# A change to a kernel

A Trainium2 kernel in raw Bass. Each change is traced through the code before it is run; then its result is given, and at the end why.

## The inputs

From the reference program:

~~~python
D_MODEL = 1024
BATCH = 1
SEQ = 256
DEPTH = 2
CHUNK = 64
D_MIX = D_MODEL
D_A = 3 * D_MIX // 8
A_BLOCK_DIM = 64
A_BLOCKS = D_A // A_BLOCK_DIM
CONV_WIDTH = 4
RG_C = 8.0
B_HEAD_DIM = 64
D_B = 3 * D_MIX // 8
B_HEADS = D_B // B_HEAD_DIM
Q_BLOCK = 128
D_C = D_MIX - D_A - D_B
C_GROUP = 16
C_GROUPS = D_C // C_GROUP
C_STATE = 64
N_IN = 2 * D_A + 3 * D_B + B_HEADS + D_C
D_FF = 2816
ALPHA = (2 * DEPTH) ** 0.25
BETA = (8 * DEPTH) ** -0.25
LN_EPS = 1e-5
RMS_EPS = 1e-6
kernel_name = "hybrid_rglru_fox_s5_macaron_deepnorm"
~~~

The reference program's inputs, by name, type and shape:

~~~text
x: float32 [1, 256, 1024]
ffn1_w_gate: float32 [2, 1024, 2816]
ffn1_w_up: float32 [2, 1024, 2816]
ffn1_w_down: float32 [2, 2816, 1024]
ln1_g: float32 [2, 1024]
ln1_b: float32 [2, 1024]
w_in: float32 [2, 1024, 2182]
conv_w: float32 [2, 4, 384]
conv_b: float32 [2, 384]
rg_w_a: float32 [2, 6, 64, 64]
rg_b_a: float32 [2, 384]
rg_w_x: float32 [2, 6, 64, 64]
rg_b_x: float32 [2, 384]
rg_lambda: float32 [2, 384]
fox_b_f: float32 [2, 6]
s5_a_re: float32 [2, 16, 64]
s5_a_im: float32 [2, 16, 64]
s5_log_dt: float32 [2, 16]
s5_b_re: float32 [2, 16, 64, 16]
s5_b_im: float32 [2, 16, 64, 16]
s5_c_re: float32 [2, 16, 16, 64]
s5_c_im: float32 [2, 16, 16, 64]
s5_d: float32 [2, 256]
s5_w_glu: float32 [2, 256, 256]
mix_norm_g: float32 [2, 1024]
w_out: float32 [2, 1024, 1024]
ln2_g: float32 [2, 1024]
ln2_b: float32 [2, 1024]
ffn2_w_gate: float32 [2, 1024, 2816]
ffn2_w_up: float32 [2, 1024, 2816]
ffn2_w_down: float32 [2, 2816, 1024]
ln3_g: float32 [2, 1024]
ln3_b: float32 [2, 1024]
~~~

## The kernel

This version passes the check below. Parts that the changes do not touch are left out, as marked.

~~~python
from contextlib import ExitStack
from collections import namedtuple
import math
import concourse.bass as bass
from concourse import mybir
ALU = mybir.AluOpType
ACT = mybir.ActivationFunctionType
F32 = mybir.dt.float32
F32R = mybir.dt.float32r
I32 = mybir.dt.int32
P = 128
DEPTH, SEQ, DM, DFF = 2, 256, 1024, 2816
KD = DM // P
# ... lines 14 to 17 left out
CGROUP, CSTATE = 16, 64
S5_TILES = (DC // CGROUP) * CSTATE // P
BLK = 4
NBLK = SEQ // BLK
CH = 2 * CGROUP
# ... lines 23 to 25 left out
PC = 256
PAIRS = DFF // PC
# ... lines 28 to 35 left out
def gate_pos(f, q):
    return FFN_BASE[f] + (0 if q == 0 else 3 * q - 1 if q < PAIRS - 1 else 3 * q - 2)
def up_pos(f, q):
    return gate_pos(f, q) + 1
def down_pos(f, q):
    return FFN_BASE[f] + (3 * q + 4 if q < PAIRS - 3 else FFN_N - PAIRS + q)
# ... lines 42 to 63 left out
TAB_C = 4
TAB_B = TAB_C + 4 + 9 + 18
TAB_CPOW = TAB_B + 24
# ... lines 67 to 72 stand in the diff
XTOK_SCALED = (2, 8, 14)
XTOK_AFFINE = (6, 12)
def trunk(nc, x, w, out):
    ctx = ExitStack()
    with ctx:
        ctx.enter_context(nc.allow_non_contiguous_dma(reason="small parameters"))
        def sb(name, shape, dt=F32):
            return ctx.enter_context(nc.sbuf_tensor(name, shape, dt))
        def shared(plain, rounded, shape):
            with nc.sbuf_tensor(plain, shape, F32) as first:
                pass
# ... lines 84 to 91 stand in the diff
        lngb = sb("lngb", [P, 2, DM])
        act_hi = sb("act_hi", [P, ACT_TILES, SEQ], F32R)
        act_lo = sb("act_lo", [P, ACT_TILES, SEQ], F32R)
# ... lines 95 to 113 left out
        cpow = sb("cpow", [P, 2, S5_TILES, BLK + 1, CH])
        kst = sb("kst", [P, S5_TILES, BLK * CH])
# ... lines 116 to 139 left out
        silu = gs[:, :, :].rearrange("p a n -> p (a n)")
        hid = uT[:, :, :].rearrange("p a n -> p (a n)")
# ... lines 142 to 144 left out
        bpow = mixbuf[:, 0:8, :].rearrange("p a n -> p (a n)").rearrange("p (r i n) -> p r i n", r=2, i=S5_TILES)
        bst = rgbuf[:, 0:8, :].rearrange("p a n -> p (a n)").rearrange("p (r i n) -> p r i n", r=2, i=S5_TILES)
        wp = fx[:, :, :, :].rearrange("p a t n -> p (a t n)")[:, 0:40].rearrange("p (a n) -> p a n", a=5)
        gflat = gin[:, :, :].rearrange("p a n -> p (a n)")
        cexp = gflat[:, 0:512].rearrange("p (a b c n) -> p a b c n", a=2, b=2, c=2)
# ... lines 150 to 155 left out
        ksb = xn[0:CH, 1, :].rearrange("p (i n) -> p i n", i=S5_TILES)
# ... lines 157 to 179 left out
        banks = ctx.enter_context(nc.psum_tensor("bank", [P, 8, 512], F32))
        bank = [banks[:, i, :] for i in range(8)]
        def sem(name):
            return ctx.enter_context(nc.semaphore(name))
        x_loaded = [sem(f"x_loaded{t}") for t in range(TT)]
        const_pool = sem("const_pool")
# ... lines 186 to 191 stand in the diff
        params_loaded = sem("params_loaded")
        x0_transposed = sem("x0_transposed")
        x_in_hi = sem("x_in_hi")
        x_in_lo = sem("x_in_lo")
        rows_final = sem("rows_final")
        c_turned = sem("c_turned")
        cpow_ready = sem("cpow_ready")
        b_turned = sem("b_turned")
        bst_ready = sem("bst_ready")
        k_summed = sem("k_summed")
        k_evac = sem("k_evac")
# ... lines 203 to 216 left out
        par_ready = sem("par_ready")
# ... lines 218 to 228 left out
        Layer = namedtuple("Layer", (
            "par_v", "par_a", "tab_step", "tok_ready", "hid_turned", "silu_done", "hid_done", "hid_hi", "hid_lo", "y_ready", "ln_v", "mv_ready", "std_ready", "xn_ready",
# ... lines 231 to 233 left out
            "f_v", "f_a",             "c_loaded", "s_ready", "l_done", "nmx_done", "p_done", "rrec_done", "pn_done", "pt_ready", "pt_evac",
            "pv_done", "ob_evac", "o_hi", "o_lo", "o_sq", "ss_ready", "gstd_done", "grstd_done", "proj_ready",
            "proj_evac"))
# ... lines 237 to 242 stand in the diff
        up_w = [w[f"ffn{f}_w_up"].rearrange("l (k p) (j n) -> l j p k n", p=P, n=PC) for f in (1, 2)]
        down_w = [w[f"ffn{f}_w_down"].rearrange("l (j k p) n -> l j p k n", p=P, k=2) for f in (1, 2)]
        win = w["w_in"].rearrange("l (k p) n -> l p k n", p=P)
# ... lines 246 to 250 left out
        def last_rows_read(engine, L, n, t, half):
            if (n, t) == (2, 1):
                engine.wait_ge(x_in_lo, L * 4 + 4 + 2)
            elif n or t:
# ... lines 255 to 273 left out
        def _(sp):
            rows_in = x[0].rearrange("(t p) n -> p t n", p=P)
            first = piece(raw, 0, 8, PC)
            for t in range(TT):
                sp.dma_start(xtok[:, t, :], rows_in[:, t, :]).then_inc(x_loaded[t], 16)
                sp.dma_start(first[:, 4 * t:4 * t + 4, :], gate_w[0][0, 0][:, 4 * t:4 * t + 4, :])\
                    .then_inc(raw_loaded[0] if t else half_loaded, 16)
            def load(n, src, k, width, cols=slice(None)):
                if n >= RING:
                    sp.wait_ge(pieces_used, n - RING + 1)
                sp.dma_start(piece(raw, n, k, width)[:, :, cols], src).then_inc(raw_loaded[slot(n)], 16)
            def small(L):
# ... lines 286 to 288 left out
                todo = [(dtrow[96:104, :], w["s5_log_dt"].rearrange("l (t g) -> l t g", g=2)[L]),
                        (dd[0:CH, :], w["s5_d"].rearrange("l (i p) -> l p i", p=CH)[L])]
                for name, key in rows.items():
# ... lines 292 to 294 left out
                    elif key in ("s5_a_re", "s5_a_im"):
# ... lines 296 to 310 left out
            def ffn(L, f):
                base = L * LAYER_N
                todo = small(L) if f == 0 else []
                def some_params(n):
                    if todo and L == 0:
                        sp.wait_ge(const_pool, 11)
                    for dst, src in todo[:n]:
                        sp.dma_start(dst, src).then_inc(params_loaded, 16)
                    del todo[:n]
                def gate(q):
                    load(base + gate_pos(f, q), gate_w[f][L, q], 8, PC)
                def up(q):
                    load(base + up_pos(f, q), up_w[f][L, q], 8, PC)
# ... lines 324 to 365 left out
        def _(pool):
# ... lines 367 to 391 left out
            for L in range(DEPTH):
# ... lines 393 to 433 left out
                def tab(ins, settle=True):
                    tabs[0] += 1
                    ins.then_inc(ly.tab_step, 1)
                    if settle:
                        pool.wait_ge(ly.tab_step, tabs[0])
# ... lines 439 to 478 left out
                pool.wait_ge(cpow_ready, 2 * L + 2)
# ... lines 480 to 495 left out
                while n < NBLK:
# ... lines 497 to 504 left out
                    tab(pool.tensor_tensor(st[:, :, n:2 * n], st[:, :, n:2 * n], t1, ALU.add))
# ... lines 506 to 518 left out
                def squares(g, src, n):
                    for t in range(n):
                        if g == 1:
                            pool.wait_ge(ly.rg_v, RG_V_GATED + t)
                        elif g == 2:
# ... lines 524 to 544 left out
        def _(act):
            A = nc.scalar
            def split_hi(n, cols=slice(None)):
                act.wait_ge(raw_loaded[slot(n)], loaded(n))
                A.activation(piece(whi, n, 8, PC)[:, :, cols], piece(raw, n, 8, PC)[:, :, cols], ACT.Copy).then_inc(hi_done, 1)
            act.wait_ge(const_pool, 11)
            A.activation(std[:, 0:1], eps[:, 0:1], ACT.Silu).then_inc(table_loaded, 1)
            for e in range(4):
                act.wait_ge(x0_transposed, e + 1)
                A.activation(xT_hi[:, 4 * (e % 2):4 * (e % 2) + 4, (e // 2) * P:(e // 2 + 1) * P],
                             bank[X_BANKS[e]][:, :].rearrange("p (a n) -> p a n", a=4), ACT.Copy).then_inc(x_in_hi, 1)
                if e == 1:
                    act.wait_ge(half_loaded, 16)
                    A.activation(whi[:, 0, 0:4 * PC], raw[:, 0, 0:4 * PC], ACT.Copy).then_inc(half_hi, 1)
            act.wait_ge(raw_loaded[0], 16)
            A.activation(whi[:, 0, 4 * PC:], raw[:, 0, 4 * PC:], ACT.Copy).then_inc(hi_done, 1)
            for L in range(DEPTH):
                ly, prev = of_layer[L], of_layer[L - 1] if L else None
                base = L * LAYER_N
                def ahead(n):
                    if n < DEPTH * LAYER_N:
                        split_hi(n)
                def silu_rows(f, t):
                    if t == 0:
                        act.wait_ge(ly.tok_ready, 2 * f + 1)
                    else:
                        act.wait_ge(pieces_used, used(L, gate_pos(f, 0)))
# ... lines 572 to 579 stand in the diff
                        src = bank[7][:, :]
                    else:
                        act.wait_ge(ly.hid_done, silu_count(f, q))
                        src = hid
                    if 2 <= q < PAIRS - 1:
# ... lines 585 to 590 stand in the diff
                    silu_rows(f, 1)
                    ahead(base + up_pos(f, 1))
                    ahead(base + down_pos(f, 0))
                    hidden_hi(f, 0)
# ... lines 595 to 624 stand in the diff
                        split_hi(base + FFN_N + 1, slice(0, VT_W))
                    else:
                        ahead(base + LAYER_N + 1)
# ... lines 628 to 644 stand in the diff
                        A.activation(kst[b * CH:(b + 1) * CH, :, b * CH:], ksb[:, :, 0:(BLK - b) * CH], ACT.Copy)\
                            .then_inc(kst_ready, 1)
                def par_fn(need, out, in_, fn, **kw):
                    act.wait_ge(ly.par_v, need)
                    A.activation(out, in_, fn, **kw).then_inc(ly.par_a, 1)
                def exponentials():
                    act.wait_ge(par_ready, L + 1)
# ... lines 652 to 660 left out
                def layer_norm(n):
# ... lines 662 to 666 left out
                    for t in range(TT):
# ... lines 668 to 676 left out
                        A.activation(xT_hi[:, 0:4, t * P:(t + 1) * P], xT_f[:, 0, :, :], ACT.Copy)\
# ... lines 678 to 684 left out
                def z_wait(e):
                    if e % 2 == 0:
                        act.wait_ge(ly.z_half, e // 2 + 1)
                    else:
                        act.wait_ge(pieces_used, used(L, MIX_BASE + e // 2))
                def evac(e, dst, fn=ACT.Copy, **kw):
                    z_wait(e)
                    A.activation(dst, bank[z_bank(e)][:, 0:SEQ], fn, **kw).then_inc(ly.z_evac, 1)
                def blocks_in():
                    z_wait(5)
                    src = bank[z_bank(4)].rearrange("p (q j s) -> p q j s", q=2, s=BLK)
                    for i in range(4):
                        for b in range(BLK):
                            A.activation(u4[b * CH:(b + 1) * CH, i::4, 1:], src[i * CH:(i + 1) * CH, :, :, b], ACT.Copy)\
# ... lines 699 to 702 left out
                def query_out(e, p):
                    z_wait(e)
                    act.wait_ge(q_ones, L + 1)
                    for h in (2 * p, 2 * p + 1):
                        ins = A.activation(qpad(h)[head_rows(h), :], bank[z_bank(e)][head_rows(h), 0:SEQ], ACT.Copy,
                                           scale=HD ** -0.5)
                    ins.then_inc(ly.z_evac, 1)
                def key_out(e, p):
                    z_wait(e)
                    for h in (2 * p, 2 * p + 1):
                        ins = A.activation(kpad[head_rows(h), h, :], bank[z_bank(e)][head_rows(h), 0:SEQ], ACT.Copy)
                    ins.then_inc(ly.z_evac, 1)
                def values_out(t):
                    z_wait(t)
                    A.activation(vv[:, t, 0:PC], bank[2 * t][:, 0:PC], ACT.Copy).then_inc(ly.z_evac, 1)
                    z_wait(2 + t)
                    A.activation(flog[:, t, :], bank[2 * t + 1][:, DB - PC:VT_W], ACT.Copy).then_inc(f_evac, 1)
                    A.activation(vv[:, t, PC:], bank[2 * t + 1][:, 0:DB - PC], ACT.Copy).then_inc(ly.z_evac, 1)
# ... lines 721 to 734 left out
                def out_hi(tile, src):
                    if tile >= ACT_TILES:
                        act.wait_ge(ly.ob_evac, tile - ACT_TILES + 1)
                    if tile > ACT_TILES:
                        act.wait_ge(pieces_used, used(L, MIX_BASE + 9))
# ... lines 740 to 742 left out
                    A.activation(out_tile(tile)[0], src, ACT.Copy, scale=prow("mix_g", g)).then_inc(ly.o_hi, 1)
# ... lines 744 to 753 left out
                def attn_turn(h):
# ... lines 755 to 757 left out
                    A.activation(probT[h % 2], bank[4][:, 0:384], ACT.Copy).then_inc(ly.pt_evac, 1)
                def attn_out(p):
                    act.wait_ge(ly.pv_done, 2 * p + 2)
                    A.activation(head_out(p), bank[5][:, 0:SEQ], ACT.Copy).then_inc(ly.ob_evac, 1)
# ... lines 762 to 781 left out
                A.activation(crow[0:HEADS, :], bank[4][0:HEADS, 0:SEQ], ACT.Copy, scale=-1.0).then_inc(c_evac, 1)
# ... lines 783 to 848 left out
        def _(vec):
# ... lines 850 to 855 left out
            V.tensor_scalar(oddg[:, 0:1], oddg[:, 1:2], -1.0, 1.0, ALU.mult, ALU.add).then_inc(const_vec, 1)
            for e in range(4):
                vec.wait_ge(x_in_hi, e + 1)
                dst = (slice(None), slice(4 * (e % 2), 4 * (e % 2) + 4), slice((e // 2) * P, (e // 2 + 1) * P))
                V.tensor_tensor(xT_lo[dst], bank[X_BANKS[e]][:, :].rearrange("p (a n) -> p a n", a=4),
                                xT_hi[dst].bitcast(F32), ALU.subtract).then_inc(x_in_lo, 1)
# ... lines 862 to 872 left out
            for L in range(DEPTH):
                ly, prev = of_layer[L], of_layer[L - 1] if L else None
                base = L * LAYER_N
                def ahead(n):
                    if n < DEPTH * LAYER_N:
                        split_lo(n)
                def hidden_rows(f, t):
                    vec.wait_ge(ly.silu_done, f * (PAIRS + 1) + t + 1)
                    if f:
                        vec.wait_ge(ly.hid_lo, PAIRS)
                    elif L:
                        vec.wait_ge(prev.hid_lo, 2 * PAIRS)
                    if t == 0:
                        vec.wait_ge(ly.tok_ready, 2 * f + 2)
                    else:
                        vec.wait_ge(pieces_used, used(L, up_pos(f, 0)))
                    cols = slice(t * PC, (t + 1) * PC)
# ... lines 890 to 901 stand in the diff
                    src = bank[7][:, :] if q == 0 else hid
                    V.tensor_tensor(lo, src.rearrange("p (a n) -> p a n", a=2), hi.bitcast(F32), ALU.subtract)\
                        .then_inc(ly.hid_lo, 1)
                def ffn(f):
                    hidden_rows(f, 0)
                    ahead(base + gate_pos(f, 1))
                    ahead(base + up_pos(f, 1))
                    hidden_rows(f, 1)
                    ahead(base + down_pos(f, 0))
                    hidden_lo(f, 0)
                    for q in range(1, PAIRS - 2):
                        if q == 1 and f == 0:
# ... lines 914 to 936 stand in the diff
                    hidden_lo(f, PAIRS - 1)
                    ahead(base + FFN_BASE[f] + FFN_N)
                ln = [0]
# ... lines 940 to 947 left out
                def log1p_argument(run, e, t, z, z2, acc):
                    run(V.tensor_scalar(t, e, 2.0, None, ALU.add))
# ... lines 950 to 953 left out
                def log1p_series(run, z, z2, acc):
                    for k in (13, 11, 9, 7, 5, 3):
                        run(V.scalar_tensor_tensor(acc, acc, 1.0 / k, z2, ALU.add, ALU.mult))
                    run(V.scalar_tensor_tensor(acc, acc, 1.0, z, ALU.add, ALU.mult))
# ... lines 958 to 966 left out
                def skip_terms():
                    at = lambda ap: ap.rearrange("p (i o) -> p i o", i=1).to_broadcast([CH, S5_TILES, CH])
                    V.tensor_tensor(dgd[0:CH, :, :], at(ident[0:CH, 0:CH]),
                                    dd[0:CH, :].rearrange("p (i o) -> p i o", o=1).to_broadcast([CH, S5_TILES, CH]),
                                    ALU.mult).then_inc(ly.dgd_ready, 1)
                    vec.wait_ge(ly.dgd_ready, 1)
                    vec.wait_ge(k_evac, 2 * L + 2)
                    V.tensor_tensor(ksb[:, :, 0:CH], ksb[:, :, 0:CH], dgd[0:CH, :, :], ALU.add).then_inc(k_diag, 1)
                def angles():
                    vec.wait_ge(par_turned, L + 1)
                    V.tensor_copy(par[:, 0:NPAR], bank[5][:, 0:NPAR]).then_inc(par_ready, 1)
                    vec.wait_ge(par_ready, L + 1)
# ... lines 979 to 982 left out
                    step(V.tensor_scalar(q(5), q(2), 1.0 / (2 * math.pi), big, ALU.mult, ALU.add))
                    step(V.tensor_scalar(q(5), q(5), -big, None, ALU.add))
# ... lines 985 to 987 left out
                    for c in (c1, c2, c3):
                        step(V.scalar_tensor_tensor(q(2), q(5), -c, q(2), ALU.mult, ALU.add))
# ... lines 990 to 992 left out
                    step(V.tensor_scalar(q(7), q(7), -1.0, math.pi / 2, ALU.mult, ALU.add))
                    assert pv[0] == PAR_V_ANGLE, pv
                def softplus():
# ... lines 996 to 999 left out
                    step(V.tensor_tensor(r(6), r(6), r(2), ALU.add))
                    step(V.tensor_scalar(r(13), r(6), RG_C, None, ALU.mult))
                    step(V.tensor_scalar(r(14), r(6), -RG_C, None, ALU.mult))
                def input_scales():
                    vec.wait_ge(ly.par_a, 7)
                    step(V.scalar_tensor_tensor(q(12), q(8), -2.0, q(8), ALU.mult, ALU.mult))
                    step(V.tensor_scalar(q(10), q(12), 1.0, None, ALU.add))
                    step(V.scalar_tensor_tensor(q(11), q(8), 2.0, q(9), ALU.mult, ALU.mult))
                    step(V.scalar_tensor_tensor(q(13), q(3), 1.0, q(4), ALU.add, ALU.mult))
                    step(V.tensor_tensor(q(13), q(13), q(10), ALU.mult))
                    step(V.tensor_tensor(q(13), q(13), q(12), ALU.add))
# ... lines 1011 to 1029 left out
                def proj_add(g, qs):
# ... lines 1031 to 1033 left out
                    for q in qs:
# ... lines 1035 to 1038 left out
                        else:
                            vec.wait_ge(pieces_used, used(L, MIX_BASE + (9 if g == 0 else 12)))
                        xs = xtok[:, q // 2, (q % 2) * 512:(q % 2 + 1) * 512]
                        V.scalar_tensor_tensor(xs, bank[proj_bank(g, q)][:, :], grstd[:, g, q // 2:q // 2 + 1], xs,
                                               ALU.mult, ALU.add).then_inc(ly.proj_evac, 1)
                def layer_norm(n):
                    g0, b0 = LN_NAMES[n] + "_g", LN_NAMES[n] + "_b"
                    f = n // 2
                    def residual(t, h):
# ... lines 1048 to 1051 left out
                        else:
                            if (t, h) < (1, 1):
                                vec.wait_ge(ly.y_ready, 3 * f + 2 * t + h + 1)
                            else:
                                vec.wait_ge(pieces_used, used(L, FFN_BASE[f] + FFN_N - 1))
# ... lines 1057 to 1077 left out
                    def finish(t):
# ... lines 1079 to 1087 left out
                        for h in range(2):
                            cols = slice(h * 512, (h + 1) * 512)
                            V.scalar_tensor_tensor(xtok[:, t, cols], xn[:, t, cols], rstd[:, t:t + 1],
                                                   lngb[:, 1, cols], ALU.mult, ALU.add).then_inc(out_ready, 1)
# ... lines 1092 to 1102 left out
                    if n == 0:
                        vec.wait_ge(ly.tab_step, TAB_DONE)
# ... lines 1105 to 1136 left out
                def conv(f):
                    for k in range(1, 4):
# ... lines 1139 to 1142 left out
                        V.scalar_tensor_tensor(xa[:, f, :], ax[:, f, k:k + SEQ], prow("conv_w", 3 * k + f),
                                               xa[:, f, :], ALU.mult, ALU.add).then_inc(ly.conv_step, 1)
# ... lines 1145 to 1155 left out
                def s5_turn_back():
                    vec.wait_ge(s_summed, L + 1)
                    vec.wait_ge(ly.tab_step, TAB_DONE)
# ... lines 1159 to 1222 left out
                def blocks_out():
                    vec.wait_ge(y_gelu, L + 1)
                    src = gin[:, 0, :].rearrange("p (q i j) -> p q i j", q=2, i=4)
                    dst = gs[:, :, :].rearrange("p q (j s) -> p q j s", s=BLK)
# ... lines 1227 to 1244 left out
                def out_lo(tile, src):
                    vec.wait_ge(ly.o_hi, tile + 1)
                    g = {0: 6, 1: 7}.get(tile, tile - 2)
                    hi, lo = out_tile(tile)
# ... lines 1249 to 1314 left out
        def _(pe):
            T = nc.tensor
            def mm3(out, a_hi, a_lo, b_hi, b_lo, first, last):
                T.matmul(out, a_hi, b_hi, start=first, stop=False)
                T.matmul(out, a_hi, b_lo, start=False, stop=False)
                return T.matmul(out, a_lo, b_hi, start=False, stop=last)
            def turn(dst, src):
                return T.transpose(dst, src, ident[:, :])
            pe.wait_ge(const_pool, 14)
            for t in range(TT):
                pe.wait_ge(x_loaded[t], 16)
                for b in range(2):
                    for k in range(4):
                        ins = turn(bank[X_BANKS[2 * t + b]][:, k * P:(k + 1) * P], xtok[:, t, (4 * b + k) * P:(4 * b + k + 1) * P])
                    ins.then_inc(x0_transposed, 1)
# ... lines 1330 to 1343 stand in the diff
                        pe.wait_ge(half_lo, 1)
                    else:
                        pe.wait_ge(lo_done, n + 1)
                    hi, lo = piece(whi, n, 8, PC), piece(wlo, n, 8, PC)
                    tok = slice(t * P, (t + 1) * P)
                    for k in part:
                        if (n, t, k) == (0, 0, 4):
                            pe.wait_ge(lo_done, 1)
                        ins = mm3(bank[bnk][:, 0:PC], xT_hi[:, k, tok], xT_lo[:, k, tok], hi[:, k, :], lo[:, k, :],
                                  k == 0, k == KD - 1)
                    return ins
                def first_pair(f):
                    g, u = base + gate_pos(f, 0), base + up_pos(f, 0)
# ... lines 1357 to 1363 left out
                    if L == 0 and f == 0:
                        rows_ready(1)
                        rows(g, 1, TOK_BANKS[1][0]).then_inc(pieces_used, 1)
                        rows(u, 0, TOK_BANKS[0][1]).then_inc(ly.tok_ready, 1)
                    else:
                        rows(u, 0, TOK_BANKS[0][1], range(0, KD // 2))
# ... lines 1370 to 1373 left out
                        rows(u, 0, TOK_BANKS[0][1], range(KD // 2, KD)).then_inc(ly.tok_ready, 1)
                        rows_ready(1)
                        rows(g, 1, TOK_BANKS[1][0]).then_inc(pieces_used, 1)
                    rows(u, 1, TOK_BANKS[1][1]).then_inc(pieces_used, 1)
                def turn_hidden(f):
                    pe.wait_ge(ly.hid_done, f * (PAIRS + 1) + 2)
                    for t in range(TT):
                        for ft in range(2):
                            ins = turn(bank[7][:, ft * SEQ + t * P:ft * SEQ + (t + 1) * P],
# ... lines 1383 to 1393 stand in the diff
                    pe.wait_ge(lo_done, n + 1)
                    for t in range(TT):
                        for h in range(2):
                            ins = down_rows(f, q, t, h)
                    ins.then_inc(pieces_used, 1)
                def down_rows(f, q, t, h):
                    n = base + down_pos(f, q)
                    hi, lo = piece(whi, n, 2, DM), piece(wlo, n, 2, DM)
                    a_hi, a_lo = hid_tiles(q)
                    tok, col = slice(t * P, (t + 1) * P), slice(h * 512, (h + 1) * 512)
                    for k in range(2):
# ... lines 1405 to 1429 stand in the diff
                        ins.then_inc(k_summed, 1)
                def ffn(f):
                    first_pair(f)
                    gate(f, 1)
                    turn_hidden(f)
# ... lines 1435 to 1465 stand in the diff
                        pe.wait_ge(lo_done, base + down_pos(f, q) + 1)
                        for h in range(2):
                            ins = down_rows(f, q, 0, h)
# ... lines 1469 to 1472 left out
                    ins.then_inc(pieces_used, 1)
# ... lines 1474 to 1477 left out
                    down_rows(f, ends[1], 1, 1).then_inc(pieces_used, 1)
                    down_rows(f, ends[2], 1, 1).then_inc(pieces_used, 1)
                def turn_rows(ly, n, t):
                    pe.wait_ge(ly.xn_ready, TT * n + t + 1)
                    if t == 0 and n != 1:
                        pe.wait_ge(ly.hid_done, (PAIRS + 1) * (n // 2 + 1))
                        if n == 0:
                            pe.wait_ge(k_evac, 2 * L + 2)
                    for b in range(2):
                        for k in range(4):
                            ins = turn(bank[LN_BANKS[n][t][b]][:, k * P:(k + 1) * P],
# ... lines 1489 to 1494 left out
                def z_event(e, part=range(KD)):
# ... lines 1496 to 1498 left out
                    hi, lo = piece(whi, n0, 8, PC), piece(wlo, n0, 8, PC)
                    c = slice(h * P, (h + 1) * P)
                    for k in part:
                        if e in V_EVENTS:
                            n = PC if e < 2 else VT_W
                            ins = mm3(bank[z_bank(e)][:, 0:n], xT_hi[:, k, c], xT_lo[:, k, c], hi[:, k, 0:n],
                                      lo[:, k, 0:n], k == 0, k == KD - 1)
                        else:
                            ins = mm3(bank[z_bank(e)][:, z_cols(e)], hi[:, k, c], lo[:, k, c], xT_hi[:, k, :],
                                      xT_lo[:, k, :], k == 0, k == KD - 1)
                    if part[-1] == KD - 1:
                        ins.then_inc(ly.z_half if h == 0 else pieces_used, 1)
                def s5_inputs():
                    pe.wait_ge(u4_ready, 16 * L + 16)
                    pe.wait_ge(ly.z_evac, 4)
                    for i in range(S5_TILES):
                        for r in range(2):
                            ins = T.matmul(banks[:, 2 + r, i * NBLK:(i + 1) * NBLK], bst[:, r, i, :], u4[:, i, 0:NBLK],
                                           start=True, stop=True)
                    ins.then_inc(s_summed, 1)
                def s5_outputs():
                    pe.wait_ge(ly.s5_v, S5_V_DONE)
                    pe.wait_ge(kst_ready, 4 * L + 4)
                    for i in range(S5_TILES):
                        dst, j = bank[2][:, i * NBLK:(i + 1) * NBLK], slice(i * NBLK, (i + 1) * NBLK)
                        T.matmul(dst, kst[:, i, :], u4[:, i, 1:], start=True, stop=False)
                        for r in range(2):
                            ins = T.matmul(dst, cpow[:, r, i, 1:, :].rearrange("p b c -> p (b c)"), s5_t[:, r, j],
                                           start=False, stop=r == 1)
                    ins.then_inc(y_summed, 1)
                def gates(f):
# ... lines 1530 to 1534 left out
                    for a in range(2):
                        ins = T.matmul(bank[3][:, a * SEQ:(a + 1) * SEQ], wrg[:, a, f, :], xa[:, f, :], start=True, stop=True)
                    ins.then_inc(ly.gates_ready, 1)
                def forget_sums():
                    pe.wait_ge(ly.f_v, F_V_DONE)
                    T.matmul(bank[4][0:HEADS, 0:SEQ], logf[:, 0, :], tri[:, :], start=True, stop=False)
# ... lines 1541 to 1603 left out
                def proj_part(g, q, tile, first, last):
# ... lines 1605 to 1607 left out
                    hi, lo = piece(whi, n, 2, DM), piece(wlo, n, 2, DM)
# ... lines 1609 to 1612 left out
                def project_s5(qs):
                    for q in qs:
                        proj_free(0, q)
                        proj_part(0, q, 0, True, False)
                        proj_part(0, q, 1, False, True).then_inc(ly.proj_ready if q < 3 else pieces_used, 1)
                def project_rg(t):
# ... lines 1619 to 1624 left out
                    if t == 1:
                        ins.then_inc(pieces_used, 1)
                    for q in (q0, q1):
                        proj_part(1, q, 4, False, True).then_inc(ly.proj_ready, 1)
                def project_attention(t):
# ... lines 1630 to 1633 left out
                    if t == 1:
                        ins.then_inc(pieces_used, 1)
                    for q in (q0, q1):
                        proj_part(2, q, 6, False, False)
                        proj_part(2, q, 7, False, True).then_inc(ly.proj_ready if q < 3 else pieces_used, 1)
# ... lines 1639 to 1711 left out
~~~

## The check

Each version is built for the chip and then run in the instruction-level simulator with its race detector on. The run must end, and the outputs must be finite and agree with the reference within bounds. A version can fail by a data race, a semaphore race, a deadlock, NaN or inf, wrong values, a read of memory that it has not written, or a refusal by the build. The simulator fills memory that was never written with NaN and refuses most reads of bytes that still belong to an earlier tile. The race detector takes semaphore waits and drains, with what follows from them, as order. Queue order serves between TensorE's matmuls and transposes, except in the row-tile case below; on another engine it does not order a compute instruction's write after an earlier compute instruction's read, whatever the distance. It also counts as data races, when nothing orders them, two engines on one PSUM bank and 32-partition quadrant, reads included; two matmuls from different row tiles of one tiling mode into one bank and quadrant; and two Pool instructions in which different Q7 cores both read or both write the same 16 partitions, the cores being counted from each operand's start partition. A wait on an engine's compute instruction covers its earlier compute instructions. Most reads of SBUF or PSUM bytes last written under another tensor's name are refused, padding included.

## Change 1, to the kernel above

~~~diff
--- before.py
+++ after.py
@@ -67,6 +67,7 @@
 TAB_DONE = TAB_CPOW + 1 + 10 + 11 * 6
 ACT_TILES = 5
 RG_V_OM = 1
+MATS = 6
 RG_V_GATED = 7
 F_V_DONE = 17
 S5_V_DONE = 10
@@ -84,8 +85,8 @@
             return first, sb(rounded, shape, F32R)
         whi = sb("whi", [P, RING, 8 * PC], F32R)
         raw, wlo = shared("raw", "wlo", [P, RING, 8 * PC])
-        xT_hi = sb("xT_hi", [P, KD, SEQ], F32R)
-        xT_lo = sb("xT_lo", [P, KD, SEQ], F32R)
+        xT = sb("xT", [P, KD, 2, SEQ], F32R)
+        xT_hi, xT_lo = xT[:, :, 0, :], xT[:, :, 1, :]
         xT_f = sb("xT_f", [P, 2, 4, P])
         xtok = sb("xtok", [P, TT, DM])
         xn = sb("xn", [P, TT, DM])
@@ -186,6 +187,8 @@
         const_vec = sem("const_vec")
         raw_loaded = [sem(f"raw_loaded{s}") for s in range(RING)]
         hi_done = sem("hi_done")
+        low_copied = sem("low_copied")
+        parts_added = sem("parts_added")
         lo_done = sem("lo_done")
         pieces_used = sem("pieces_used")
         lngb_loaded = sem("lngb_loaded")
@@ -237,6 +240,10 @@
         of_layer = [Layer(*(sem(f"{n}{l}") for n in Layer._fields)) for l in range(DEPTH)]
         def used(L, pos):
             return L * LAYER_N + pos + 1
+        def gate_sums_done(L, f, q):
+            return 2 * ((PAIRS - 1) * (2 * L + f) + q) - 1
+        def up_sums_done(L, f, q):
+            return gate_sums_done(L, f, q) + 1
         def silu_count(f, q):
             return f * (PAIRS + 1) + q + 2
         gate_w = [w[f"ffn{f}_w_gate"].rearrange("l (k p) (j n) -> l j p k n", p=P, n=PC) for f in (1, 2)]
@@ -572,8 +579,19 @@
                     cols = slice(t * PC, (t + 1) * PC)
                     A.activation(silu[:, cols], bank[TOK_BANKS[t][0]][:, 0:PC], ACT.Silu).then_inc(ly.silu_done, 1)
                 def silu_pair(f, q):
-                    act.wait_ge(pieces_used, used(L, gate_pos(f, q)))
-                    A.activation(silu, bank[4][:, :], ACT.Silu).then_inc(ly.silu_done, 1)
+                    act.wait_ge(parts_added, gate_sums_done(L, f, q))
+                    A.activation(silu, silu, ACT.Silu).then_inc(ly.silu_done, 1)
+                def low_part(f, q, first, dst):
+                    if first == 4:
+                        act.wait_ge(pieces_used, used(L, gate_pos(f, q)))
+                        act.wait_ge(ly.hid_done, silu_count(f, q - 1))
+                    else:
+                        act.wait_ge(pieces_used, used(L, up_pos(f, q)))
+                        act.wait_ge(ly.hid_lo, PAIRS * f + q)
+                        if q == 1:
+                            act.wait_ge(ly.hid_turned, f + 1)
+                    A.activation(dst.rearrange("p (a n) -> p a n", a=2), banks[:, first:first + 2, SEQ:], ACT.Copy)\
+                        .then_inc(low_copied, 1)
                 def hidden_hi(f, q):
                     if q == 0:
                         act.wait_ge(ly.hid_turned, f + 1)
@@ -585,6 +603,10 @@
                         act.wait_ge(pieces_used, used(L, down_pos(f, q - 2)))
                     A.activation(hid_tiles(q)[0], src.rearrange("p (a n) -> p a n", a=2), ACT.Copy)\
                         .then_inc(ly.hid_hi, 1)
+                def gate_part(f, q):
+                    low_part(f, q, 4, silu)
+                def up_part(f, q):
+                    low_part(f, q, 6, hid)
                 def ffn(f):
                     silu_rows(f, 0)
                     ahead(base + gate_pos(f, 1))
@@ -595,30 +617,36 @@
                     for q in range(1, PAIRS - 2):
                         if q == 2 and f == 0:
                             exponentials()
-                            outputs_in()
+                        gate_part(f, q)
+                        ahead(base + gate_pos(f, q + 1))
                         silu_pair(f, q)
                         if q == 2 and f == 0:
                             sines()
-                        ahead(base + gate_pos(f, q + 1))
+                        elif q == 3 and f == 0:
+                            outputs_in()
                         ahead(base + up_pos(f, q + 1))
+                        up_part(f, q)
                         hidden_hi(f, q)
+                        if f == 0 and MATS <= q < MATS + 2:
+                            inputs_in(2 * (q - MATS))
+                        elif f == 0 and q == MATS + 2:
+                            responses_in()
                         if q < PAIRS - 3:
                             ahead(base + down_pos(f, q))
+                    gate_part(f, PAIRS - 2)
+                    ahead(base + gate_pos(f, PAIRS - 1))
                     silu_pair(f, PAIRS - 2)
                     if f == 0:
-                        inputs_in(0)
-                    ahead(base + gate_pos(f, PAIRS - 1))
+                        responses()
                     ahead(base + up_pos(f, PAIRS - 1))
+                    up_part(f, PAIRS - 2)
                     hidden_hi(f, PAIRS - 2)
-                    if f == 0:
-                        inputs_in(2)
                     ahead(base + down_pos(f, PAIRS - 3))
-                    if f == 0:
-                        responses_in()
-                        responses()
+                    gate_part(f, PAIRS - 1)
+                    ahead(base + down_pos(f, PAIRS - 2))
                     silu_pair(f, PAIRS - 1)
-                    ahead(base + down_pos(f, PAIRS - 2))
                     ahead(base + down_pos(f, PAIRS - 1))
+                    up_part(f, PAIRS - 1)
                     hidden_hi(f, PAIRS - 1)
                     ahead(base + FFN_BASE[f] + FFN_N)
                     if f == 0:
@@ -628,17 +656,17 @@
                 def outputs_in():
                     act.wait_ge(c_turned, L + 1)
                     for r in range(2):
-                        A.activation(cpow[:, r, :, 0, :], bank[7][:, r * SEQ:(r + 1) * SEQ], ACT.Copy)\
+                        A.activation(cpow[:, r, :, 0, :], bank[5][:, r * SEQ:(r + 1) * SEQ], ACT.Copy)\
                             .then_inc(cpow_ready, 1)
                 def inputs_in(first):
                     for n in (first, first + 1):
                         act.wait_ge(b_turned, 4 * L + n + 1)
-                        A.activation(bst[:, n // 2, 4 * (n % 2):4 * (n % 2) + 4, :], bank[5 + 2 * (n % 2)][:, :], ACT.Copy)\
+                        A.activation(bst[:, n // 2, 4 * (n % 2):4 * (n % 2) + 4, :], bank[4 + n % 2][:, :], ACT.Copy)\
                             .then_inc(bst_ready, 1)
                 def responses_in():
                     for n in range(2):
                         act.wait_ge(k_summed, 2 * L + n + 1)
-                        A.activation(ksb[:, 4 * n:4 * n + 4, :], bank[5 + 2 * n][0:CH, :], ACT.Copy).then_inc(k_evac, 1)
+                        A.activation(ksb[:, 4 * n:4 * n + 4, :], bank[4 + n][0:CH, :], ACT.Copy).then_inc(k_evac, 1)
                 def responses():
                     act.wait_ge(k_diag, L + 1)
                     for b in range(BLK):
@@ -890,12 +918,16 @@
                     V.tensor_tensor(hid[:, cols], silu[:, cols], bank[TOK_BANKS[t][1]][:, 0:PC], ALU.mult)\
                         .then_inc(ly.hid_done, 1)
                 def hidden(f, q):
+                    both = hid.rearrange("p (a n) -> p a n", a=2)
+                    vec.wait_ge(low_copied, up_sums_done(L, f, q))
+                    V.tensor_tensor(both, banks[:, 6:8, 0:SEQ], both, ALU.add).then_inc(parts_added, 1)
+                    vec.wait_ge(parts_added, up_sums_done(L, f, q))
                     vec.wait_ge(ly.silu_done, silu_count(f, q))
-                    vec.wait_ge(pieces_used, used(L, up_pos(f, q)))
-                    vec.wait_ge(ly.hid_lo, PAIRS * f + q)
-                    if q == 1:
-                        vec.wait_ge(ly.hid_turned, f + 1)
-                    V.tensor_tensor(hid, silu, bank[6][:, :], ALU.mult).then_inc(ly.hid_done, 1)
+                    V.tensor_tensor(hid, silu, hid, ALU.mult).then_inc(ly.hid_done, 1)
+                def gate_sums(f, q):
+                    both = silu.rearrange("p (a n) -> p a n", a=2)
+                    vec.wait_ge(low_copied, gate_sums_done(L, f, q))
+                    V.tensor_tensor(both, banks[:, 4:6, 0:SEQ], both, ALU.add).then_inc(parts_added, 1)
                 def hidden_lo(f, q):
                     vec.wait_ge(ly.hid_hi, PAIRS * f + q + 1)
                     hi, lo = hid_tiles(q)
@@ -914,23 +946,26 @@
                             spread_steps()
                         elif q == 2 and f == 0:
                             angles()
+                        gate_sums(f, q)
                         ahead(base + gate_pos(f, q + 1))
                         ahead(base + up_pos(f, q + 1))
                         hidden(f, q)
                         if q == 2 and f == 0:
                             softplus()
                         hidden_lo(f, q)
+                        if q == MATS + 2 and f == 0:
+                            skip_terms()
                         if q < PAIRS - 3:
                             ahead(base + down_pos(f, q))
                         if q == 2 and f == 0:
                             input_scales()
+                    gate_sums(f, PAIRS - 2)
                     ahead(base + gate_pos(f, PAIRS - 1))
                     ahead(base + up_pos(f, PAIRS - 1))
                     hidden(f, PAIRS - 2)
                     hidden_lo(f, PAIRS - 2)
                     ahead(base + down_pos(f, PAIRS - 3))
-                    if f == 0:
-                        skip_terms()
+                    gate_sums(f, PAIRS - 1)
                     ahead(base + down_pos(f, PAIRS - 2))
                     ahead(base + down_pos(f, PAIRS - 1))
                     hidden(f, PAIRS - 1)
@@ -1330,14 +1365,18 @@
             for L in range(DEPTH):
                 ly, prev = of_layer[L], of_layer[L - 1] if L else None
                 base = L * LAYER_N
-                def features(n, bnk):
+                def features(n, bnk, second=None):
                     pe.wait_ge(lo_done, n + 1)
                     hi, lo = piece(whi, n, 8, PC), piece(wlo, n, 8, PC)
                     for ft in range(2):
+                        if ft and second:
+                            pe.wait_ge(*second)
                         for k in range(KD):
                             c = slice(ft * P, (ft + 1) * P)
-                            ins = mm3(bank[bnk][:, ft * SEQ:(ft + 1) * SEQ], hi[:, k, c], lo[:, k, c],
-                                      xT_hi[:, k, :], xT_lo[:, k, :], k == 0, k == KD - 1)
+                            T.matmul(bank[bnk + ft][:, :], hi[:, k, c], xT[:, k, :, :].rearrange("p a n -> p (a n)"),
+                                     start=k == 0, stop=False)
+                            ins = T.matmul(bank[bnk + ft][:, 0:SEQ], lo[:, k, c], xT_hi[:, k, :], start=False,
+                                           stop=k == KD - 1)
                     ins.then_inc(pieces_used, 1)
                 def rows(n, t, bnk, part=range(KD)):
                     if n == 0 and t == 0:
@@ -1383,11 +1422,19 @@
                                        hid[:, t * PC + ft * P:t * PC + (ft + 1) * P])
                     ins.then_inc(ly.hid_turned, 1)
                 def gate(f, q):
-                    pe.wait_ge(ly.silu_done, silu_count(f, q - 1))
-                    features(base + gate_pos(f, q), 4)
+                    if q == 1:
+                        pe.wait_ge(ly.silu_done, silu_count(f, 0))
+                        features(base + gate_pos(f, q), 4, (ly.hid_done, silu_count(f, 0)))
+                    else:
+                        pe.wait_ge(parts_added, gate_sums_done(L, f, q - 1))
+                        features(base + gate_pos(f, q), 4)
                 def up(f, q):
-                    pe.wait_ge(ly.hid_done, silu_count(f, q - 1))
-                    features(base + up_pos(f, q), 6)
+                    if q == 1:
+                        pe.wait_ge(ly.hid_done, silu_count(f, 0))
+                        features(base + up_pos(f, q), 6, (ly.hid_lo, PAIRS * f + 1))
+                    else:
+                        pe.wait_ge(parts_added, up_sums_done(L, f, q - 1))
+                        features(base + up_pos(f, q), 6)
                 def down(f, q):
                     n = base + down_pos(f, q)
                     pe.wait_ge(ly.hid_lo, PAIRS * f + q + 1)
@@ -1405,25 +1452,29 @@
                         ins = mm3(bank[2 * t + h][:, :], a_hi[:, k, tok], a_lo[:, k, tok], hi[:, k, col], lo[:, k, col],
                                   q == 0 and k == 0, q == PAIRS - 1 and k == 1)
                     return ins
+                def outputs_turned():
+                    pe.wait_ge(ly.tab_step, TAB_C)
+                    pe.wait_ge(parts_added, gate_sums_done(L, 0, 2))
+                    for r in range(2):
+                        for q in range(2):
+                            ins = turn(bank[5][:, (2 * r + q) * P:(2 * r + q + 1) * P],
+                                       cexp[:, q, r, :, :].rearrange("p a b -> p (a b)"))
+                    ins.then_inc(c_turned, 1)
                 def inputs_turned(first):
                     pe.wait_ge(ly.tab_step, TAB_B)
+                    pe.wait_ge(parts_added, gate_sums_done(L, 0, MATS + first // 2))
                     for n in (first, first + 1):
-                        if n == 0:
-                            pe.wait_ge(par_ready, L + 1)
-                        elif n == 1:
-                            pe.wait_ge(cpow_ready, 2 * L + 2)
-                        else:
-                            pe.wait_ge(bst_ready, 4 * L + n - 1)
                         for i in range(4):
-                            ins = turn(bank[5 + 2 * (n % 2)][:, i * P:(i + 1) * P], bpow[:, n // 2, 4 * (n % 2) + i, :])
+                            ins = turn(bank[4 + n % 2][:, i * P:(i + 1) * P], bpow[:, n // 2, 4 * (n % 2) + i, :])
                         ins.then_inc(b_turned, 1)
                 def responses():
                     pe.wait_ge(ly.tab_step, TAB_CPOW)
+                    pe.wait_ge(parts_added, gate_sums_done(L, 0, MATS + 2))
                     for n in range(2):
                         pe.wait_ge(bst_ready, 4 * L + n + 3)
                         for i in range(4 * n, 4 * n + 4):
                             for r in range(2):
-                                ins = T.matmul(bank[5 + 2 * n][0:CH, (i % 4) * P:(i % 4 + 1) * P],
+                                ins = T.matmul(bank[4 + n][0:CH, (i % 4) * P:(i % 4 + 1) * P],
                                                bpow[:, r, i, (BLK - 1) * CH:],
                                                cpow[:, r, i, 0:BLK, :].rearrange("p b c -> p (b c)"),
                                                start=r == 0, stop=r == 1)
@@ -1435,31 +1486,33 @@
                     up(f, 1)
                     if f == 0:
                         pe.wait_ge(dt_spread, L + 1)
+                        pe.wait_ge(parts_added, gate_sums_done(L, 0, 1))
                         turn(bank[5][:, 0:P], parR[:, :]).then_inc(par_turned, 1)
                     down(f, 0)
+                    if f == 0:
+                        pe.wait_ge(par_ready, L + 1)
                     gate(f, 2)
+                    up(f, 2)
                     if f == 0:
-                        pe.wait_ge(ly.tab_step, TAB_C)
-                        for r in range(2):
-                            for q in range(2):
-                                ins = turn(bank[7][:, (2 * r + q) * P:(2 * r + q + 1) * P],
-                                           cexp[:, q, r, :, :].rearrange("p a b -> p (a b)"))
-                        ins.then_inc(c_turned, 1)
-                    up(f, 2)
+                        outputs_turned()
                     down(f, 1)
                     for q in range(3, PAIRS - 2):
+                        if f == 0 and q == 3:
+                            pe.wait_ge(cpow_ready, 2 * L + 2)
+                        elif f == 0 and q in (MATS + 1, MATS + 2):
+                            pe.wait_ge(bst_ready, 4 * L + 2 * (q - MATS))
                         gate(f, q)
                         up(f, q)
+                        if f == 0 and MATS <= q < MATS + 2:
+                            inputs_turned(2 * (q - MATS))
+                        elif f == 0 and q == MATS + 2:
+                            responses()
                         down(f, q - 1)
                     if f == 0:
-                        inputs_turned(0)
-                    gate(f, PAIRS - 2)
-                    up(f, PAIRS - 2)
-                    if f == 0:
-                        inputs_turned(2)
-                        responses()
-                    gate(f, PAIRS - 1)
-                    up(f, PAIRS - 1)
+                        pe.wait_ge(k_evac, 2 * L + 2)
+                    for q in (PAIRS - 2, PAIRS - 1):
+                        gate(f, q)
+                        up(f, q)
                     ends = (PAIRS - 3, PAIRS - 2, PAIRS - 1)
                     for q in ends:
                         pe.wait_ge(ly.hid_lo, PAIRS * f + q + 1)
~~~

### Trace

1. The hunks, in order.
- Constants: `MATS = 6`.
- Buffers: `xT_hi` and `xT_lo` become two views of one `xT` [P, KD, 2, SEQ]; total bytes unchanged.
- Semaphores: `low_copied` and `parts_added` are new.
- Helpers: `gate_sums_done` and `up_sums_done`.
- ACT, `silu_pair` / `low_part`: copies columns SEQ: of banks 4-5 into `silu` and of banks 6-7 into `hid`; silu runs in place.
- ACT, `ffn`: new order; `outputs_in` moves to q == 3, the `inputs_in` calls to q == 6 and 7, `responses_in` to q == 8, `responses` later.
- ACT, S5 evacuations: banks 5 and 4 + n.
- Vector: `gate_sums`, a two-step `hidden`, `skip_terms` moved.
- PE, `features`: one 512-column matmul per k plus one 256-column matmul, over two banks.
- PE, `gate` / `up`: wait on `parts_added`, with a second wait for the odd bank at q == 1.
- PE, S5 helpers and `ffn`: new banks, new places, new waits on `par_ready`, `cpow_ready`, `bst_ready`, `k_evac`.

2. Arithmetic of `features`. For feature half ft, `hi` times `[xT_hi | xT_lo]` fills all 512 columns of bank `bnk + ft`, with `start` at k == 0. `lo` times `xT_hi` adds into columns 0:256 with `start=False`. The start clears the bank's bits and the 512 columns are then set, so the second matmul accumulates, as the Trainium skill's PSUM page states for matmuls without `first_mm`. The three products are split as columns 0:256 plus columns 256:512, and the Vector addition joins them. Output is 512 fp32, exactly one bank. Columns 256:512 are in no matmul with `stop=True`; the same page says `last_mm` has no observable effect on hardware. The values are right.

3. Operands. `tensor_tensor(both, banks[:, 4:6, 0:SEQ], both, ADD)` has one PSUM input and one SBUF input, which is legal. The ACT copy reads PSUM [P, 2, 256] into a [P, 2, 256] view of SBUF. `silu` and `hid` are views of `gs` and `uT`; ACT writes every element before Vector reads it.

4. Counts. PAIRS = 2816 / 256 = 11, so q = 1..10 goes through `features`. `gate_sums_done(0,0,1)` = 1, `up_sums_done(0,0,1)` = 2, q == 10 gives 19 and 20, and f == 1, q == 1 gives 21. ACT increments `low_copied` gate, up, gate, up, and Vector increments `parts_added` in the same order. Each is incremented by one engine only, and the counts agree.

5. Can the ACT copy overwrite `silu` or `hid` too early? The gate copy waits for `hid_done` at `silu_count(f, q - 1)`, so the last product has read `silu`. The up copy waits for `hid_lo` at `PAIRS * f + q`, so `hidden_lo` of q - 1 has read `hid`. `hidden_lo` itself waits for `hid_hi`, which covers ACT's own read. At q == 1, `hid_turned` covers PE's read. Closed.

6. Can PE overwrite banks 4-7 too early? For q >= 2, `gate` waits on Vector's `parts_added`, and Vector waited on `low_copied` first, so both readers are covered. At q == 1, bank 4 waits on `silu_done`, bank 5 on `hid_done` of both row halves, bank 6 on `hid_done`, bank 7 on `hid_lo` of pair 0, whose source was bank 7. Closed.

7. The parameter turn, L = 0. After `up(f, 1)` PE waits `parts_added >= 1` and writes bank 5. Vector's `angles`, ahead of `gate_sums(0, 2)`, copies it and raises `par_ready`; PE waits `par_ready` before `gate(f, 2)`. ACT's `exponentials` precedes `gate_part(0, 2)`. Nothing in that chain needs gate 2, so it moves.

8. The C turn. PE runs `gate(2)`, `up(2)`, then `outputs_turned`, which waits `tab_step` at TAB_C and `parts_added >= 3`. The third addition needs `gate_part(0, 2)`, which needs only gate 2. `c_turned` is then raised and `down(f, 1)` follows. The Pool lines that lead to TAB_C are left out; if they do stall, PE stops even earlier.

9. What does PE meet next? In `for q in range(3, PAIRS - 2)`, the first trip:
`if f == 0 and q == 3: pe.wait_ge(cpow_ready, 2 * L + 2)`, and only then `gate(f, q)`. For L = 0 PE needs `cpow_ready` = 2 before it issues gate 3.

Who raises it? `outputs_in`, twice, in its loop over r. Pool's printed line only waits on it. The question is where ACT calls it.

10. ACT's trip with q == 2 runs `exponentials`, `gate_part(0, 2)`, `ahead`, `silu_pair(0, 2)`, `sines`, `ahead`, `up_part(0, 2)`, `hidden_hi(0, 2)`, `ahead`. `outputs_in` is not there: it sits in `elif q == 3 and f == 0`.

The trip with q == 3 begins with `gate_part(f, q)`, that is `low_part(0, 3, 4, silu)`, whose first wait is `act.wait_ge(pieces_used, used(L, gate_pos(f, q)))`. `gate_pos` is `FFN_BASE` + 3 * 3 - 1, the ninth piece of this FFN (positions 0 to 8), so the wait is for nine pieces of it.

PE has then finished gate 0, up 0, gate 1, up 1, down 0, gate 2, up 2, down 1: positions 0 to 7, eight pieces. The ninth increment is the last matmul of gate 3.

11. Can anything break the circle? ACT must pass `gate_part(0, 3)` and then `silu_pair(0, 3)`, which waits `parts_added` = 5, before it reaches `outputs_in`. Vector's fifth addition waits `low_copied` = 5, which is that same blocked copy. PE must pass the `cpow_ready` wait before gate 3. Each engine's program is sequential, so neither moves past its wait. `pieces_used` is raised by PE's matmuls, and PE is stopped. The only other way out would be an increment of `cpow_ready` in a left-out line, but a target of 2 per layer is fully accounted for by `outputs_in`, whose own first wait, `c_turned`, is already met. The circle closes on every schedule: PE waits for ACT's `cpow_ready`, ACT waits for PE's gate 3.

12. The remaining moves, briefly. `inputs_turned(0)` at q == 6 comes after `up(6)`, and ACT's `inputs_in(0)` after `hidden_hi(6)`, still in trip 6, before PE's `bst_ready` wait in trip 7; that order is sound. The same holds for trips 7 and 8. `responses_in` is in ACT's trip 8, `skip_terms` in Vector's trip 8, and PE's `k_evac` wait precedes `gate(9)`; ACT's next `gate_part` follows `responses_in`. These evacuations precede the gate that waits for them; only `outputs_in` is one trip late.

13. Weighing. No race or illegal operand appears in the printed lines before this point, and the arithmetic is right. The circle between `pe.wait_ge(cpow_ready, 2 * L + 2)` and `act.wait_ge(pieces_used, ...)` in `gate_part(0, 3)` is met in the first FFN of layer 0 and does not depend on timing. The forecast is that the kernel hangs there.

Verdict before the run: it deadlocks (chance of passing: 3 in 100).

### Result

The version deadlocked.

~~~text
DeadlockException: Deadlock detected!
simulate(): machine quiescent with 21 timeline(s) still parked — deadlock:
  core 0 I-106: parked on SemWait { wait: SyncWait { sync_type: semaphore, id: 113, ant_name: Some("pieces_used"), wait_mode: sem_ge_imm, wait_value: Some(9), wait_reg: None }, receive_overhead_ns: 0 }
  core 0 I-1092: parked on SemWait { wait: SyncWait { sync_type: semaphore, id: 113, ant_name: Some("pieces_used"), wait_mode: sem_ge_imm, wait_value: Some(9), wait_reg: None }, receive_overhead_ns: 4 }
  core 0 I-2467: parked on SemWait { wait: SyncWait { sync_type: semaphore, id: 110, ant_name: Some("low_copied"), wait_mode: sem_ge_imm, wait_value: Some(5), wait_reg: None }, receive_overhead_ns: 7 }
  core 0 I-4313: parked on SemWait { wait: SyncWait { sync_type: semaphore, id: 121, ant_name: Some("cpow_ready"), wait_mode: sem_ge_imm, wait_value: Some(2), wait_reg: None }, receive_overhead_ns: 12 }
  core 0 I-540: parked on SemWait { wait: SyncWait { sync_type: semaphore, id: 121, ant_name: Some("cpow_ready"), wait_mode: sem_ge_imm, wait_value: Some(2), wait_reg: None }, receive_overhead_ns: 35 }
[cut]
~~~

## Trying a fix

Steps 9 to 11 found this fault. I-4313 or I-540 is PE before gate 3 at `cpow_ready` 2; I-1092 or I-106 is ACT in `gate_part(0, 3)` at `pieces_used` 9; I-2467 is Vector at `low_copied` 5. The message is cut. `outputs_in` must precede that copy.

~~~diff
--- before.py
+++ after.py
@@ -618,4 +618,6 @@
                         if q == 2 and f == 0:
                             exponentials()
+                        elif q == 3 and f == 0:
+                            outputs_in()
                         gate_part(f, q)
                         ahead(base + gate_pos(f, q + 1))
@@ -623,6 +625,4 @@
                         if q == 2 and f == 0:
                             sines()
-                        elif q == 3 and f == 0:
-                            outputs_in()
                         ahead(base + up_pos(f, q + 1))
                         up_part(f, q)
~~~

ACT already reached the top of trip 3 in the failing run, and PE had passed `outputs_turned`, so `c_turned` lets both copies run and `cpow_ready` reaches 2 before gate 3 reuses bank 5. No count or buffer changes, and layer 1 follows the same order. The remaining risk is a fault that the deadlock hid in the later S5 turns, the ring or the left-out lines; the printed waits there look sound. Chance of passing: 85 in 100.

The patched version passed the check.

The run confirms that calling `outputs_in` before `gate_part(0, 3)` ends the deadlock, and shows no second fault in the simulator; the patched version was not run on a chip. The patch cures the fault. It gives up only the new place of `outputs_in` behind `silu_pair(0, 3)`; PE's wait for `cpow_ready` before gate 3 stays.

## Why change 1 failed

The deciding rule comes from the code: each engine runs its program in order, so a wait cannot be met by an increment that lies behind it, nor by one on another engine that first waits for work behind it. The original kernel called `outputs_in` in ACT's trip 2, and PE's one printed wait for `cpow_ready` was in `inputs_turned(0)`, after the loop. A chip would hang too (not run); the Trainium skill's page Debugging Trainium Hangs names unsatisfiable semaphore waits as a usual cause.

The trace in hindsight. The forecast was right, by the right cause: steps 9 to 11 decided it. Step 8 is false in "which needs only gate 2": `low_part` with `first == 4` also waits for `hid_done` at `silu_count(0, 1)` = 3, and `exponentials()` comes before it; both are met, as the machine got past them. Step 6 rested on the left-out `TOK_BANKS` for which banks the row halves use, and step 8 on left-out Pool lines. The patched version's pass supports, in the simulator only, steps 2 to 6 and 12 on accumulation, counts and bank reuse.

To carry over. When a change moves a wait earlier on one engine, or the matching increment later on another, write out both engines' orders around them and check that the increment does not stand behind a wait for work that the first wait holds back, directly or through a third engine.
